# A change to a kernel

A Trainium2 kernel in Tile. Each change is traced through the code before it is run; then its result is given, and at the end why.

## The inputs

From the reference program:

~~~python
D_MODEL = 1024
BATCH = 1
SEQ = 1024
DEPTH = 2
N_MIXERS = 2
CONV_WIDTH = 3
HEAD_DIM = 64
N_Q_HEADS = D_MODEL // HEAD_DIM
N_KV_HEADS = 4
GROUP = N_Q_HEADS // N_KV_HEADS
WINDOW = 128
BLOCK = 128
D_FF = ((8 * D_MODEL // 3 + 255) // 256) * 256
QKV_WIDTH = (N_Q_HEADS + 2 * N_KV_HEADS) * HEAD_DIM
N_CONV_LAYERS = (DEPTH + 1) // 2
N_ATTN_LAYERS = DEPTH // 2
EPS = 1e-6
kernel_name = "hybrid_shortconv_swa_sink_alibi_swiglu"
_drawn_inputs = setup_inputs
def setup_inputs(seed: int = 0) -> dict:
    key = jax.random.key(seed)
    ks = jax.random.split(key, 14)
    f32 = jnp.float32
    d = D_MODEL
    def w(k, shape, fan_in):
        return jax.random.normal(k, shape, f32) * (fan_in ** -0.5)
    return {
        "x": jax.random.normal(ks[0], (BATCH, SEQ, d), f32),
        "conv_w_in": w(ks[1], (N_CONV_LAYERS, d, 3 * d), d),
        "conv_w": w(ks[2], (N_CONV_LAYERS, CONV_WIDTH, d), CONV_WIDTH),
        "conv_w_out": w(ks[3], (N_CONV_LAYERS, d, d), d),
        "attn_w_qkv": w(ks[4], (N_ATTN_LAYERS, d, QKV_WIDTH), d),
        "attn_q_gain": 1.0 + 0.05 * jax.random.normal(ks[5], (N_ATTN_LAYERS, HEAD_DIM), f32),
        "attn_k_gain": 1.0 + 0.05 * jax.random.normal(ks[6], (N_ATTN_LAYERS, HEAD_DIM), f32),
        "attn_sinks": 0.5 * jax.random.normal(ks[7], (N_ATTN_LAYERS, N_Q_HEADS), f32),
        "attn_w_o": w(ks[8], (N_ATTN_LAYERS, N_Q_HEADS * HEAD_DIM, d), N_Q_HEADS * HEAD_DIM),
        "norm_mixer": 1.0 + 0.05 * jax.random.normal(ks[9], (DEPTH, d), f32),
        "norm_ffn": 1.0 + 0.05 * jax.random.normal(ks[10], (DEPTH, d), f32),
        "ffn_w_gate_up": w(ks[11], (DEPTH, d, 2 * D_FF), d),
        "ffn_w_down": w(ks[12], (DEPTH, D_FF, d), D_FF),
    }
def setup_inputs(seed=0):
    import zlib
    import numpy as np
    out = dict(_drawn_inputs(seed))
    spreads = {}
    factors = {'attn_q_gain': 6.288, 'attn_k_gain': 6.275, 'attn_sinks': 200.0}
    for name, (base, spread) in spreads.items():
        noise = np.random.default_rng([zlib.crc32(name.encode()), seed]).standard_normal(out[name].shape)
        drawn = base * np.exp(spread * noise) if base else spread * noise
        out[name] = __import__('jax').numpy.asarray(drawn.astype(out[name].dtype))
    for name, factor in factors.items():
        out[name] = (out[name] * factor).astype(out[name].dtype)
    return out
~~~

## The kernel

This version passes the check below. Parts that the changes do not touch are left out, as marked.

~~~python
import heapq
from collections import deque
from contextlib import ExitStack
from types import SimpleNamespace
import concourse.bass as bass
import concourse.tile as tile
from concourse import mybir
from concourse._compat import with_exitstack
F32 = mybir.dt.float32
F32R = mybir.dt.float32r
AF = mybir.ActivationFunctionType
ALU = mybir.AluOpType
P = 128
D = 1024
T = 1024
NK = D // P
NB = T // P
HD = 64
NH = 16
DFF = 2816
NF = DFF // P
# ... lines 22 to 24 left out
NKV = 4
# ... lines 26 to 28 left out
C_GAIN = 0
# ... lines 30 to 39 left out
SUB = P // 2
# ... lines 41 to 45 left out
KEYS_AS_PAIR = 4
# ... lines 47 to 51 left out
KINDS = 7
SUMS = {2: 3, 3: 0, 5: 2, 6: 1}
GROUP = 4
HALF = T // 2
# ... lines 56 to 61 left out
def trunk_kernel(ctx: ExitStack, tc: tile.TileContext, xT, small, w_in, w_out, w_q, w_v, w_o, w_gu, w_dn, out):
    nc = tc.nc
    sb = ctx.enter_context(tc.tile_pool(name="sb", bufs=1))
    pm = ctx.enter_context(tc.tile_pool(name="pm", bufs=1, space=bass.MemoryType.PSUM))
    dve, act, pool, pe = nc.vector, nc.scalar, nc.gpsimd, nc.tensor
    uid = [0]
    def slot(tag, shape=(P, D), dtype=F32, bufs=1):
        uid[0] += 1
        return sb.tile(list(shape), dtype, tag=tag, name=f"{tag}_{uid[0]}", bufs=bufs)
# ... lines 71 to 74 left out
        return pm.tile([P, 512], F32, tag=tag, name=f"{tag}_{uid[0]}", bufs=4 if tag == "acc" else 1)
    def plain(ap):
        return ap.bitcast(F32)
# ... lines 78 to 107 left out
    def load_w(src, n, hi_eng=act, lo_eng=dve):
# ... lines 109 to 130 left out
    def product(ps, w, operands, n=None):
# ... lines 132 to 138 left out
        for src, c in ps.parts:
# ... lines 140 to 145 left out
        slot(tag, bufs=2)
# ... lines 147 to 156 left out
    def finish_x(stage, m, first, hi_eng=act, ss_eng=pool, parts=1):
# ... lines 158 to 180 left out
        act.activation(y, t, AF.Exp, scale=-0.5)
# ... lines 182 to 195 left out
        ps = bank("P3")
# ... lines 197 to 200 left out
    def token_r_rows():
# ... lines 202 to 204 left out
        hi, lo = slot("G3", dtype=F32R), slot("G4", dtype=F32R)
        m, t, rb = slot("G2"), slot("G5"), slot("G0")
# ... lines 207 to 221 left out
        for src, c in ps.parts:
# ... lines 223 to 225 left out
        ps = Acc()
# ... lines 227 to 231 left out
    def conv_layer(follow):
# ... lines 233 to 247 left out
        ps = bank("P3")
# ... lines 249 to 277 left out
        line = Line()
        at = line.at
        line.end = -2 * 18 * MM
# ... lines 281 to 283 left out
        rows = [None, None]
        r = {}
        def mean():
# ... lines 287 to 323 left out
        plan_ = [("bx", 1), ("bx", 2), ("bx", 3), ("cc", 2), ("bx", 4), ("bx", 5), ("cc", 4), ("bx", 6), ("bx", 7), ("cc", 6)]
# ... lines 325 to 336 left out
        def keep(name, ps, tag, t):
            it = {}
            def copy(i):
                if not it:
                    it["x"] = slot(tag)
                act.copy(it["x"][:, halves[i]], ps.half(i))
# ... lines 343 to 345 left out
        def scale(h, m):
# ... lines 347 to 352 left out
        def part(p, odd, h):
# ... lines 354 to 393 left out
        def taps(j, h, u_of, t):
            w = [cst[:, C_CONV + i * NK + j : C_CONV + i * NK + j + 1] for i in range(NCONV)]
            c = halves[h]
            def first():
# ... lines 398 to 413 left out
        def unit_product(u, k, tag, direct):
# ... lines 415 to 424 left out
            else:
                raw_of = {
# ... lines 427 to 502 left out
        def unit_weights(u, t):
# ... lines 504 to 511 left out
            def first():
# ... lines 513 to 574 left out
        C_OF = {0: (0, 0), 1: (0, 0), 2: (0, 1), 3: (1, 1), 4: (1, 0), 5: (1, 1), 6: (0, 1)}
# ... lines 576 to 580 left out
        def out_product(u, k):
# ... lines 582 to 587 left out
            odd, h = C_OF[k]
            return get, 2 * u + odd, h
        def lead_in(done):
# ... lines 591 to 638 left out
            first = {}
# ... lines 640 to 690 left out
    class Line:
# ... lines 692 to 696 left out
        def at(self, t, f, *args):
            self.n += 1
            heapq.heappush(self.heap, (t, self.n, f, args))
        def work(self, n, f, *args):
            self.parts.append((self.end, f, args))
            self.end += n * MM
# ... lines 703 to 725 left out
    def added_sums(dst, parts, line, t, gap):
        def copy(i):
            if isinstance(parts[i], list):
                for j, part in enumerate(parts[i]):
                    nc.sync.dma_start(dst[i][j], part)
            else:
                nc.sync.dma_start(dst[i], parts[i])
# ... lines 733 to 736 left out
        for i, (to, of) in enumerate(((0, 2), (2, 3), (3, 0), (1, 3))):
# ... lines 738 to 748 left out
    def sums_in_place(it, i=0, n=2):
        raw = it["raw"]
# ... lines 751 to 760 left out
    def split_steps(out_hi, out_lo, raw, lo_eng=dve):
# ... lines 762 to 765 left out
    def split_steps_of_minus(out_hi, out_lo, raw, lo_eng=dve):
# ... lines 767 to 770 left out
    def scheme(line, ring_tags, before=None):
        at = line.at
        units = {}
        def rooms(tags):
# ... lines 775 to 790 left out
        raws = before.raws if before else {"n": 0}
# ... lines 792 to 796 left out
        def split_granule(it, raw_of, n, room, t, lo_eng=dve):
            def hi():
                w, it["tag"] = room()
                it["w"] = w
                raw = raw_of()
                it["steps"] = split_steps(w[:, 0, 0 : n * P], w[:, 1, 0 : n * P], raw, lo_eng)
                it["steps"][0]()
            at(t, hi)
            at(t + 0.8, lambda: it["steps"][1]())
# ... lines 806 to 817 left out
        def ring_granule(n, ops_of, j, bank_of, start, stop, src=None, raw_of=None, room=None, split=True, lo_eng=dve, lead=LEAD):
            it = {}
            t = line.end
            if src is not None:
                at(t - lead - 7.0, load_raw, it, src, n)
                raw_of = lambda: it["raw"]
# ... lines 824 to 835 left out
        return SimpleNamespace(
            units=units,
            rooms=rooms,
            ring=ring,
            raws=raws,
            ring_room=ring_room,
            load_raw=load_raw,
            split_granule=split_granule,
# ... lines 844 to 849 left out
        def put(k, p, src, t, lo_eng=dve, minus=False):
# ... lines 851 to 861 left out
    def channel_mixer(layer, next_stage, src_of, operands, raw_tags, extra_tags, keep_tags, slots, begin_with=(), first_w=None, line=None, lead_in=None, before=None, follow=None):
        line = line or Line()
        at = line.at
# ... lines 865 to 870 left out
        units, rooms, ring, ring_room = tools.units, tools.rooms, tools.ring, tools.ring_room
        load_raw, split_granule, granule_work = tools.load_raw, tools.split_granule, tools.granule_work
# ... lines 873 to 883 left out
                    it["steps"] = split_steps(it["w"].hi[:, c], it["w"].lo[:, c], it["w"].raw[:, c])
# ... lines 885 to 903 left out
        def tail_part(h, m, ks):
# ... lines 905 to 908 left out
            for k in ks:
                def three(k=k):
                    hi, lo = w()
# ... lines 912 to 926 left out
        def tail_done(h, m, t):
            c = slice(h * HALF, h * HALF + HALF)
            aside = layer == 0 and h == 1 and m % 2
            first = (h, aside) not in begun
# ... lines 931 to 951 left out
        def half_chain(h, t):
            v = {}
            def mean():
# ... lines 955 to 958 left out
            def guess():
# ... lines 960 to 972 left out
        def scale(h, m):
            c = slice(h * HALF, h * HALF + HALF)
            g0 = C_GAIN + (1 if layer == 0 else 3) * NK
            g = cst[:, g0 + m : g0 + m + 1]
            dve.scalar_tensor_tensor(X[m][:, c], X[m][:, c], g, units["rows", h], ALU.mult, ALU.mult)
# ... lines 978 to 1019 left out
        for odd in (0, 1):
# ... lines 1021 to 1083 left out
        def unit_product(u, k, tag, direct):
# ... lines 1085 to 1099 left out
            else:
                raw_of = {
# ... lines 1102 to 1190 left out
        def unit_weights(u, t):
# ... lines 1192 to 1198 left out
            def first():
# ... lines 1200 to 1215 left out
        def next_operand(m, h, t):
# ... lines 1217 to 1222 left out
            def lo():
# ... lines 1224 to 1226 left out
            at(t + 0.9, lo)
        def down_product(u, k, granules):
# ... lines 1229 to 1240 left out
            t = line.end
            m, h = {0: (m1, 0), 1: (m1, 0), 2: (m1, 1), 3: (m2, 1), 4: (m2, 0), 5: (m2, 1), 6: (m1, 1)}[k]
            c = slice(h * HALF, h * HALF + HALF)
            op = ALU.subtract if k in (3, 4, 6) else ALU.add
# ... lines 1245 to 1250 left out
            first = (k, u) in ((1, 0), (5, 0))
            def square():
                sq = slot(f"s{h}", (P, HALF)) if first else slot("WL", (P, HALF), bufs=2)
                act.activation(sq, X[m][:, c], AF.Square)
                if first:
# ... lines 1256 to 1259 left out
            if not first:
# ... lines 1261 to 1264 left out
        steady_begins = line.end
        steady(GROUP, 0)
        steady(GROUP, 1)
        begin = line.end + 7 * (NF - GROUP) * unit - 2 * unit
        for u in range(GROUP, NF):
            more = u + 1 < NF
            unit_weights(u, line.end)
# ... lines 1272 to 1288 left out
        if layer == 0:
            first_added_sums(1, line, begin + 10.0, 18.0)
            for i, (u, n) in enumerate(((0, 2), (2, 2), (KEYS_AS_PAIR, 1))):
# ... lines 1292 to 1297 left out
        staging = deque(["G10", "G11"])
        at(begin - 5 * unit, staging.append, "G8")
        at(begin + 8.5, staging.append, "G9")
        def load_hidden(k, i, t, t_split):
            n = min(2, PAIRS - 2 * i)
            it = {}
            def load():
                it["tag"] = staging.popleft()
                it["raw"] = slot(it["tag"], (P, 2, HALF))[:, 0:n]
                nc.sync.dma_start(it["raw"], hidden[layer][i][k, 0:n].rearrange("j p c -> p j c"))
            def hi():
                o = HB[k][i] = slot(slots2[k][i], (P, 2, 2, HALF), F32R)
                split = split_steps_of_minus if k in (4, 6) else split_steps
                it["steps"] = split(o[:, 0:n, 0, :], o[:, 0:n, 1, :], it["raw"])
                it["steps"][0]()
            def lo():
                it["steps"][1]()
                staging.append(it["tag"])
            at(t, load)
            at(t_split, hi)
            at(t_split + 1.2, lo)
        for i, d in enumerate((7.6, 7.0, 4.7, 4.2, 3.2, 1.6)):
            load_hidden(0, i, begin - d * unit, begin - (d - 2.2) * unit)
        for k in range(1, KINDS):
            s = begin + GROUP * down * k
# ... lines 1323 to 1327 left out
        for m, d in ((0, 1.0), (2, 1.5), (1, 2.0), (3, 2.5), (4, 17.0), (6, 20.0), (5, 22.0), (7, 22.5)):
            at(begin + d, load_x, m)
# ... lines 1330 to 1332 left out
        assert abs(line.end - begin - GROUP * down) < 1e-3
        for k in range(1, KINDS):
            if k == KINDS - 1 and next_stage is not None:
                t = line.end
                for i, (m, h) in enumerate([(m, 0) for m in range(NK)] + [(m, 1) for m in range(1, NK, 2)]):
# ... lines 1338 to 1346 left out
    def after_silu(op):
        issue_behind(op, state["silu"], "of use to the attention layer only")
    def attention_layer():
        line = yield
        at = line.at
        begin = line.end
# ... lines 1353 to 1356 left out
        def constants():
            dve.tensor_scalar(sinks, sinks, -1.0, None, ALU.mult)
            dve.scalar_tensor_tensor(qkg, qkg, 1.0 / HD**0.5, cst[:, C_KG : C_KG + 1], ALU.mult, ALU.mult)
# ... lines 1360 to 1364 left out
        def head_mean(st):
            m = slot("hr_m", (P, NB, 2), bufs=2)
            dve.scalar_tensor_tensor(
                m,
                st[:, 0 : 2 * NB].rearrange("p (b h) -> p b h", h=2),
                1.0 / HD,
# ... lines 1371 to 1379 left out
        def head_guess(y, inv):
            act.activation(y, y, AF.Exp, scale=-0.5)
# ... lines 1382 to 1389 left out
        it = {}
# ... lines 1391 to 1393 left out
        def operand_sums(p, tags, t):
            s = {}
            even, odd = 2 * p, 2 * p + 1
            ge, go = (cst[:, C_GAIN + 2 * NK + m : C_GAIN + 2 * NK + m + 1] for m in (even, odd))
            mo = minus_gain[:, odd : odd + 1]
            def first():
                if len(tags) == 2:
                    s["tiles"] = [slot(tag, (P, 2, 2, HALF), F32R) for tag in tags]
                    s["t"] = [a[:, i] for a in s["tiles"] for i in (0, 1)]
                else:
                    s["t"] = [slot(tag, (P, 2, HALF), F32R) for tag in tags]
                summed[p] = s["t"]
                if not workspace:
                    rooms_ = [slot(tag) for tag in ("G7", "G4")]
# ... lines 1408 to 1410 left out
                act.activation(s["b12"], X[even][:, hi_half], AF.Copy, scale=ge)
            def sum_(i):
                raw = s["raw"]
                of, g, less = (
                    (X[even][:, lo_half], ge, s["b12"]),
                    (X[odd][:, hi_half], mo, raw[0]),
                    (X[odd][:, hi_half], go, s["b12"]),
                    (X[odd][:, lo_half], mo, raw[1]),
                )[i]
                dve.scalar_tensor_tensor(raw[i], of, g, less, ALU.mult, ALU.subtract)
            def hi(i):
                act.copy(s["t"][i][:, 0], s["raw"][i])
            def lo(i):
                dve.tensor_tensor(s["t"][i][:, 1], s["raw"][i], plain(s["t"][i][:, 0]), ALU.subtract)
            def store_one(i):
                nc.gpsimd.dma_start(q_ops[p, i], plain(s["t"][i]).rearrange("p j c -> p (j c)"))
            def store(i):
                dst = q_ops[p, 2 * i : 2 * i + 2].rearrange("k p c -> p k c")
                nc.gpsimd.dma_start(dst, plain(s["tiles"][i]).rearrange("p k j c -> p k (j c)"))
            at(t, first)
            for n, i in enumerate((0, 2, 1, 3)):
                at(t + 0.7 + 0.7 * n, sum_, i)
                at(t + 1.45 + 0.7 * n, hi, i)
                at(t + 3.5 + 0.7 * n, lo, i)
            for i in (0, 1) if len(tags) == 2 else range(4):
                at(t + 6.4, store if len(tags) == 2 else store_one, i)
        def project_v(q):
            ps = []
            for i in range(4):
                if i % 2 == 0:
                    pb = bank("acc")
                ps.append(pb[:, (i % 2) * 256 : (i % 2) * 256 + 256])
                t = slice((4 * q + i) * P, (4 * q + i + 1) * P)
                for k in range(NK):
                    wh, wl = it["wv"][k // 4]
                    c = slice((k % 4) * 256, (k % 4) * 256 + 256)
                    pe.matmul(ps[i], xs[k][:, 0, t], wh[:, c], start=k == 0, stop=False)
# ... lines 1448 to 1462 stand in the diff
            copy = act.copy if eng is act else eng.tensor_copy
            copy(wide.rearrange("p (b h d) -> p b h d", b=4, h=2), y.unsqueeze(3).to_broadcast([P, 4, 2, HD]))
        def turn_blocks(pb, wide):
            for b in range(4):
                t = slice(b * P, (b + 1) * P)
# ... lines 1468 to 1473 left out
        def score_buffers():
            g2 = slot("G2")
            s_bufs.append(slot("s0", (P, 2, 2 * P)))
# ... lines 1477 to 1480 left out
        def keys_and_values():
# ... lines 1482 to 1486 left out
            def split_v(q):
                raw = it["wv", q].raw
                hi, lo = (slot(f"G{8 + 2 * i + q}", dtype=F32R) for i in (0, 1))
                dve.tensor_copy(hi, raw)
                dve.tensor_tensor(lo, raw, plain(hi), ALU.subtract)
                it.setdefault("wv", []).append((hi, lo))
            t = begin
# ... lines 1494 to 1501 left out
            def mean():
# ... lines 1503 to 1510 left out
                dve.tensor_scalar(m, it["ps"][:, 0:NB], 1.0 / D, EPS, ALU.mult, ALU.add)
                dve.tensor_scalar(it["eps"], m, EPS, None, ALU.mult)
                rsqrt(it["r"], m, (P, NB))
            def part(g, e, i):
                if g not in kz:
                    kz[g] = pair_slot(f"A{g}"), pair_slot(f"A{g + 2}")
                hi, lo = kz[g]
                raw = key_raw[g]
                rows, rest = (slice(x * HD, (x + 1) * HD) for x in (e, 1 - e))
                if i == 0:
# ... lines 1521 to 1529 stand in the diff
                    it["v", q] = project_v(q)
                line.work(51, f)
            project_values(0)
            line.work(4, mean)
            at(line.end + 0.05, token_rows)
            project_values(1)
            operand_sums(3, ("G8", "G10", "G9", "G11"), line.end + 0.1)
# ... lines 1537 to 1546 left out
        seq = [(KEYS_AS_PAIR, k) for k in KEY_ORDER] + [(u, k) for u in range(NK // 2) for k in QUERY_ORDER]
        n_first = 2 * KINDS
        rooms = {}
        even_raw = {}
        last_raw = {}
        def pair_rooms():
            wr = slot("WR", (P, 2, 4 * P), bufs=2)
            rooms["held"] = slot("WR", (P, 2, HALF), bufs=2)
# ... lines 1555 to 1568 stand in the diff
                src = {0: w_q[0, u][:, 0], 1: w_q[0, u][:, 1], 4: w_q[1, u][:, 1]}
                src = src[k] if k in src else q_sums[SUMS[k], u][:, 0 : 4 * P]
                nc.sync.dma_start(raw_room(j), src)
            elif j == len(seq):
                nc.sync.dma_start(raw_room(j).rearrange("p (k c) -> p k c", c=P), w_o[0][:, 0 : len(early), :])
        def split_granule(j, hi_eng=dve, lo_eng=pool):
            g, raw = gran_room(j), raw_room(j)
            act.copy(g[:, 0], raw) if hi_eng is act else hi_eng.tensor_copy(g[:, 0], raw)
            lo_eng.tensor_tensor(g[:, 1], raw, plain(g[:, 0]), ALU.subtract)
        def bank_of(u, k):
            four = rooms["banks"]
            return four[2] if k in (4, 5, 6) else four[(u + 1) % 2 if k != 1 else u % 2]
# ... lines 1581 to 1587 stand in the diff
        def raw_of_odd(u):
            if u == KEYS_AS_PAIR:
                if 1 not in key_raw:
                    key_raw[1] = slot("G4")
                return key_raw[1], None
            if u + 1 < NK // 2:
                return rooms["odd"], None
# ... lines 1595 to 1598 left out
        def finish(u, k, soon):
            held = lambda i: rooms["held"][:, i]
            even = lambda h: raw_of_even(u)[:, halves_of[h]]
            odd = lambda h: raw_of_odd(u)[0][:, halves_of[h]]
            ps = lambda: bank_of(u, k)
            if k == 0:
                soon(lambda: act.copy(held(1), ps()))
            if k == 5:
                soon(lambda: act.activation(held(0), ps(), AF.Copy, scale=-1.0))
            if k == 2:
                soon(lambda: act.copy(even(1), ps()))
            if k == 6:
                soon(lambda: dve.tensor_tensor(even(1), ps(), even(1), ALU.add))
# ... lines 1612 to 1619 stand in the diff
            return xs[2 * p + (k != 0)][:, :, halves_of[k == 6]]
        def three(j, p, x):
            u, k = seq[j]
            ps, g = bank_of(u, k), gran_room(j)
            c = slice(p * P, (p + 1) * P)
            begin, end = k in (0, 1, 4, 5) and p == 0, p == NK // 2 - 1
            for i, (w, b) in enumerate(((0, 0), (0, 1), (1, 0))):
                pe.matmul(ps, g[:, w, c], x[:, b, :], start=begin and i == 0, stop=end and i == 2, skip_group_check=True)
                yield
        def first_pairs():
            begins = {}
            at(begin + 1.0, pair_rooms)
            s = {}
            def squares(g, h):
                if h == 0:
                    s["side", g] = slot(f"G{5 + g}")
                c = halves_of[h]
                act.activation(s["side", g][:, c], key_raw[g][:, c], AF.Square)
            def stats(g):
                s["st", g] = bank("P3")
                head_stats(s["st", g], s["side", g], 0, NB)
# ... lines 1641 to 1643 left out
            def guess(g):
                s["t", g] = head_guess(s["y", g], None)
            def newton(g):
                head_newton(s["y", g], s["t", g], s["m", g])
            def wide(g, q):
                spread(act, s["side", g][:, halves_of[q]], s["y", g][:, 4 * q : 4 * q + 4, :])
            def rows(g, q):
                s["rows"] = bank("P3")
                turn_blocks(s["rows"], s["side", g][:, halves_of[q]])
            def scale(g, q):
                raw = key_raw[g][:, halves_of[q]]
                dve.scalar_tensor_tensor(raw, raw, qkg, s["rows"], ALU.mult, ALU.mult)
            def all_of(steps):
                for _ in steps:
# ... lines 1658 to 1662 left out
            def stats_work(g):
                line.work(4, stats, g)
                t = line.end
                at(t + 0.1, log, g)
                at(t + 0.9, guess, g)
                at(t + 1.6, newton, g)
                for q in (0, 1):
                    at(t + 2.4 + 0.6 * q, wide, g, q)
# ... lines 1671 to 1724 stand in the diff
                act.activation(t["side"][h], t["raw"][:, h * 512 : h * 512 + 512], AF.Square)
            def stats_of():
                t["st"] = bank(pos["free"])
                for h in (0, 1):
                    head_stats(t["st"], t["side"][h], 4 * h, 4)
            def mean():
                t["m"] = head_mean(t["st"])
                t["y"] = head_log(t["m"])
            def guess():
                t["t"] = head_guess(t["y"], cst[:, C_INVS + 2 * i : C_INVS + 2 * i + 2])
            def newton():
                head_newton(t["y"], t["t"], t["m"])
            def halves(e):
                rows = [slice(0, HD), slice(HD, P)]
                return rows[e], rows[1 - e]
            def raw_half(h, rows):
                return t["raw"][rows, h * 512 : h * 512 + 512].rearrange("p (s q) -> p s q", q=SUB)
            def part_hi(h, e):
                rows, _ = halves(e)
                if h == 0 and e == 0:
# ... lines 1745 to 1756 stand in the diff
                (first + 0.5, [lambda: squares(1)]),
                (1.5 + first, [stats_of, mean]),
                (2 + first, [guess, newton]),
                (rows[0] - 1.5, [lambda: wide_of(0)]),
                (rows[0] - 0.5, [lambda: wide_of(1)]),
                (rows[0], [lambda: rows_of(0)]),
                (rows[1], [lambda: rows_of(1)]),
                (rows[1], [lambda: part_hi(0, 0), lambda: part_hi(0, 1)]),
                (rows[1] + 0.5, [lambda: part_lo(0, 0)]),
                (rows[1] + 1, [lambda: part_lo(0, 1)]),
                (rows[1] + 1.5, [lambda: part_hi(1, 0), lambda: part_hi(1, 1), lambda: part_lo(1, 0)]),
# ... lines 1768 to 1774 stand in the diff
            s = 2 * b + sub
            k0 = max(s - 2, 0) * SUB
            return k0, (s + 1) * SUB - k0
        def scores(i, b):
            hi, lo = kz[i // 4]
            g = i % 2
            ps = bank("P0").rearrange("p (e c) -> p e c", e=2)
            for sub in (0, 1):
# ... lines 1783 to 1786 left out
                pe.matmul(ps[:, sub, 0:n], q, lo[:, g, kc], start=False, stop=True)
            S[i, b] = {"ps": ps}
        def maxima(i, b):
# ... lines 1790 to 1794 left out
            for sub in (0, 1):
                _, n = sub_keys(b, sub)
                end = (3 + sub) * SUB
                live = s[:, sub, end - n : end]
# ... lines 1799 to 1809 left out
                u["live"].append(live)
                u["mx"].append(mx)
        def exponents(i, b):
# ... lines 1813 to 1815 left out
            for sub in (0, 1):
                live = u["live"][sub]
                den = sums[i // 2, b // 4][:, (2 * b + sub) % 8, i % 2 : i % 2 + 1]
                act.activation(live, live, AF.Exp, bias=u["mx"][sub], scale=-1.0, accum_out=den)
# ... lines 1820 to 1827 left out
        def turn_hi(i, b):
            ps = PT[i, b]
            both = slot(f"G{b % 2}", (P, 2, 2, 2, P), F32R)
            f = key_blocks(b)[0]
            act.copy(both[:, 0, f:], ps[:, f:])
            PT[i, b] = (ps, both)
        def turn_lo(i, b):
            ps, both = PT[i, b]
            f = key_blocks(b)[0]
            dve.tensor_tensor(both[:, 1, f:], ps[:, f:], plain(both[:, 0, f:]), ALU.subtract)
        def values(i, b):
# ... lines 1839 to 1844 left out
            for n, kb in enumerate(kbs):
                blk = b - 1 + kb
                first, last = n == 0, n == len(kbs) - 1
                vb = v[blk // 4][:, blk % 4, g].rearrange("p l d -> p (l d)")
                pe.matmul(ps, vb, th[:, kb], start=first, stop=False)
                pe.matmul(ps, vb, tl[:, kb], start=False, stop=last)
            p = i // 2
            if b == 0 and i % 2 == 0:
                if p < 2:
                    for h in (0, 1):
                        O[p, h] = slot(f"G{8 + 2 * p + h}", (P, 2, HALF))
                else:
                    both = slot(("A2", "XS6")[p - 2], (P, 2, 2, HALF))
                    O[p, 0], O[p, 1] = both[:, 0], both[:, 1]
            PV[i, b] = ps
        def keep_o(i, b):
            ps = PV.pop((i, b))
            rows = slice((i % 2) * HD, (i % 2 + 1) * HD)
            o = O[i // 2, b // 4][rows, :, (b % 4) * P : (b % 4 + 1) * P].rearrange("p e (s q) -> p s e q", q=SUB)
            ps = ps.rearrange("p s (e q) -> p s e q", q=SUB)
            act.copy(o, ps[0:HD])
            dve.tensor_tensor(o, ps[HD:P], o, ALU.add)
        def divide_steps(p, h, k):
            it = {}
            def sink():
                t = least[p, h]
                tiles = sinks[:, 2 * p : 2 * p + 2]
                pool.tensor_tensor(t, t, tiles.unsqueeze(1).to_broadcast([P, 8, 2]), ALU.subtract)
                act.activation(t, t, AF.Exp)
                pool.tensor_tensor(sums[p, h], sums[p, h], t, ALU.add)
            def wide():
# ... lines 1876 to 1878 left out
                it["wide"] = slot("s1", (P, HALF))
                spread(pool, it["wide"], d[:, 4 * k : 4 * k + 4, :])
# ... lines 1881 to 1883 left out
            def scale():
                c = slice(k * 2 * P, (k + 1) * 2 * P)
                o = O[p, h][:, :, c].rearrange("p e (s q) -> p s e q", q=SUB)
                dve.tensor_tensor(o, o, it["ps"].rearrange("p (s e q) -> p s e q", s=4, q=SUB), ALU.mult)
            return wide, rows, scale, sink
        due = {}
        divisions = {}
        for p in range(NK // 2):
            for h in (0, 1):
                for k in (0, 1):
                    *steps, sink = divide_steps(p, h, k)
                    divisions[p, h, k] = wide, rows, scale = steps
                    n = 16 * p + 16 + 6 * h + 2 * k
                    if k == 0:
                        due.setdefault(n - 4, []).append(sink)
                    due.setdefault(n - 2, []).append(wide)
                    due.setdefault(n, []).extend([rows, scale])
# ... lines 1901 to 1905 left out
        agenda = {}
        def plan(d, f):
            agenda.setdefault(pos["step"] + d, []).append(f)
        def planned_early():
            for f in agenda.pop(pos["step"] - 0.5, []):
                f()
        def planned():
            for f in agenda.pop(pos["step"], []):
                f()
            pos["step"] += 1
        def step(work, full=True):
# ... lines 1917 to 1920 left out
            def piece():
                next(work, None)
# ... lines 1923 to 1940 left out
        def split_o(i, tag, d):
            o_split[i] = pair_slot(tag)
            for h in (0, 1):
                hi, lo = split_o_half(i, h, pool)
                plan(d + h, hi)
                plan(d + h + 0.5, lo)
        def split_o_half(i, h, lo_eng):
            hi, lo = (o_split[i][:, j, h * HALF : h * HALF + HALF] for j in (0, 1))
            raw = lambda: O[i // 2, h][:, i % 2, :]
            return (
                lambda: act.copy(hi, raw()),
                lambda: lo_eng.tensor_tensor(lo, raw(), plain(hi), ALU.subtract),
            )
        early = list(range(EARLY))
        late = list(range(EARLY, NK))
        def soon(f):
            plan(-0.5 if pos["piece"] == 0 else 0, f)
        loads = [(k, p) for u, k in seq[n_first:] if k in STREAMED for p in range(NK // 2)]
# ... lines 1959 to 1969 stand in the diff
                k, p = loads[n]
# ... lines 1971 to 1985 stand in the diff
                    x = room(used["n"]) if streamed else part_of_x(k, p)
                    steps = three(j, p, x)
                    for i in range(3):
                        next(steps)
                        n += 1
# ... lines 1991 to 1993 left out
                        if i == 2 and p == NK // 2 - 1:
                            finish(u, k, soon)
                            if k == 1:
                                keep_q(2 * u, lambda u=u: raw_of_even(u))
                            if k == 4:
                                raw, side = raw_of_odd(u)
                                keep_q(2 * u + 1, lambda raw=raw: raw, side, later=3 if u + 1 < NK // 2 else 2)
                        if n % 7 in (2, 4, 5, 0):
                            yield
        keys_and_values()
        yield
        E = mybir.EngineType
        with tc.manual_schedule(engines={E.PE, E.Activation, E.DVE, E.Pool, E.SP}):
            rooms["banks"] = [bank("acc") for _ in range(4)]
# ... lines 2008 to 2018 stand in the diff
                for i, n in ((0, 36), (1, 39), (2, 41), (3, 43)):
                    if pos["n"] == n:
                        split_o(i, ("A0", "XS1", "XS3", "XS5")[i], 0)
                step(work)
            run(work)
            pos["values"] = None
            j = len(seq)
            w = SimpleNamespace(hi=gran_room(j)[:, 0], lo=gran_room(j)[:, 1])
# ... lines 2027 to 2029 left out
            for m in range(NK):
                acc = Acc()
                work = product(acc, w, o_split, len(early))
                for k in range(len(early)):
# ... lines 2034 to 2038 left out
                    if m == NK - 1 and k == 0:
                        for t, tag in ((NK - 2, "XS0"), (NK - 1, "XS2")):
                            o_split[t] = pair_slot(tag)
                            for i, f in enumerate(split_o_half(t, 0, dve)):
                                plan(0.5 + i, f)
                        for t, tag in enumerate(("WH", "WL")):
# ... lines 2045 to 2047 left out
                            for i, f in enumerate(split_steps(first_w[t]["w"][:, 0], first_w[t]["w"][:, 1], raw)):
                                plan(1 + t + 0.5 * i, f)
                    step(work, full=(k != REST or m in (2, 5)) and pos["n"] < NU + 3)
                    if m + 1 < NK and k in (1, 2):
                        w_next.split(2 * (k - 1), 2, act, pool)
                run(work)
                plan(0, lambda m=m, acc=acc: add_x(m, acc))
                w = w_next
            assert pos["n"] == NU + 3 and not todo
            while agenda:
# ... lines 2058 to 2060 left out
        for e in (0, 1):
            wide, rows, scale = divisions[NK // 2 - 1, 1, e]
            hi, lo = split_o_half(NK - 2 + e, 1, dve)
            begin_with += [(0.0 + 2.7 * e, wide), (2.6 + 2.5 * e, rows), (2.6 + 2.5 * e, scale), (6.5 + 1.2 * e, hi), (7.5 + 1.2 * e, lo)]
# ... lines 2065 to 2098 left out
def _small(inp):
# ... lines 2100 to 2105 left out
    for s, g in enumerate(gains):
# ... lines 2107 to 2116 left out
    c[:HD, C_HALF] = 1.0
    c[HD:, C_HALF + 1] = 1.0
# ... lines 2119 to 2122 left out
def _layout(inp):
    import numpy as np
    qkv = inp["attn_w_qkv"][0]
    rows = np.arange(NH * HD).reshape(NH, HD)
    q_cols = rows[HEADS].reshape(-1)
    o_rows = rows[HEADS].reshape(NK // 2, 2, 2, HD).transpose(0, 2, 1, 3).reshape(-1)
    qk = np.concatenate([qkv[:, q_cols], qkv[:, NH * HD : NH * HD + 256]], axis=1)
    wv = qkv[:, NH * HD + 256 :]
    return {
# ... lines 2132 to 2135 left out
        "w_q": _pair_tiles(qk).reshape(NK // 2 + 1, 2, P, 2, 4 * P).swapaxes(0, 1).copy(),
# ... lines 2137 to 2142 left out
def kernel(**inputs):
# ... lines 2144 to 2148 left out
    args = [
        nc.dram_tensor(f"in_{n}", arrays[n].shape, mybir.dt.from_np(arrays[n].dtype), kind="ExternalInput").ap()
        for n in _NAMES
    ]
    args.append(nc.dram_tensor("out_0", (D, T), F32, kind="ExternalOutput").ap())
# ... lines 2154 to 2157 left out
~~~

## The check

Each version is built for the chip and then run in the instruction-level simulator with its race detector on. The run must end, and the outputs must be finite and agree with the reference within bounds. A version can fail by a data race, a semaphore race, a deadlock, NaN or inf, wrong values, a read of memory that it has not written, or a refusal by the build. The simulator fills memory that was never written with NaN and refuses most reads of bytes that still belong to an earlier tile. Tile gives a tile its slot at its first write; tiles of one tag take their slots in the order in which the code first writes them, while other ready work may be reordered; a deadlock over slots is found when the kernel is built. The race detector takes semaphore waits and drains, with what follows from them, as order. Queue order serves between TensorE's matmuls and transposes, except in the row-tile case below; on another engine it does not order a compute instruction's write after an earlier compute instruction's read, whatever the distance. It also counts as data races, when nothing orders them, two engines on one PSUM bank and 32-partition quadrant, reads included; two matmuls from different row tiles of one tiling mode into one bank and quadrant; and two Pool instructions in which different Q7 cores both read or both write the same 16 partitions, the cores being counted from each operand's start partition. A wait on an engine's compute instruction covers its earlier compute instructions. Most reads of SBUF or PSUM bytes last written under another tensor's name are refused, padding included.

## Change 1, to the kernel above

~~~diff
--- before.py
+++ after.py
@@ -1448,15 +1448,17 @@
                     pe.matmul(ps[i], xs[k][:, 0, t], wl[:, c], start=False, stop=False)
                     pe.matmul(ps[i], xs[k][:, 1, t], wh[:, c], start=False, stop=k == NK - 1)
             return ps
-        def keep_v(q, i):
-            if True:
-                if i == 0:
-                    v.append(slot(f"A{4 + q}", (P, 4, NKV, 2, HD), F32R))
-                ps = it["v", q]
+        def keep_v(q, pair):
+            if pair == 0:
+                v.append(slot(f"A{4 + q}", (P, 4, NKV, 2, HD), F32R))
+            two = []
+            for i in (2 * pair, 2 * pair + 1):
+                src = it["v", q][i].rearrange("p (g d) -> p g d", d=HD)
                 rb = it["r"][:, 4 * q + i : 4 * q + i + 1]
-                hi, lo = v[q][:, i, :, 0, :], v[q][:, i, :, 1, :]
-                src = ps[i].rearrange("p (g d) -> p g d", d=HD)
+                two.append((v[q][:, i, :, 0, :], v[q][:, i, :, 1, :], src, rb))
+            for hi, lo, src, rb in two:
                 act.activation(hi, src, AF.Copy, scale=rb)
+            for hi, lo, src, rb in two:
                 dve.scalar_tensor_tensor(lo, src, rb, plain(hi), ALU.mult, ALU.subtract)
         kz = {}
         def spread(eng, wide, y):
@@ -1521,9 +1523,11 @@
                     act.copy(hi[rows, e, :], raw[rows, :])
                 elif i == 1:
                     dve.tensor_copy(hi[rest, e, :], raw[rows, :])
+                elif i == 2:
+                    eng = dve if (g, e) == (0, 0) else pool
+                    eng.tensor_tensor(lo[rows, e, :], raw[rows, :], plain(hi[rows, e, :]), ALU.subtract)
                 else:
-                    to = rows if i == 2 else rest
-                    dve.tensor_tensor(lo[to, e, :], raw[rows, :], plain(hi[rows, e, :]), ALU.subtract)
+                    act.copy(lo[rest, e, :], plain(lo[rows, e, :]))
             it["part"] = part
             def project_values(q):
                 def f():
@@ -1555,14 +1559,14 @@
             rooms["spare"] = slot("WH", (P, 2, HALF), F32R, bufs=2)
             rooms["odd"] = slot("WH", bufs=2)
             wl = [slot("WL", (P, 2, 4 * P), F32R, bufs=2) for _ in range(2)]
-            g0, g1 = (slot(f"G{i}", (P, 2, 4 * P)) for i in (0, 1))
-            rooms["raws"] = [x[:, i] for x in (wr, g0, g1) for i in (0, 1)]
+            g0 = slot("G0", (P, 2, 4 * P))
+            rooms["raws"] = [x[:, i] for x in (wr, g0) for i in (0, 1)]
             rooms["grans"] = wl + [rooms["spare"], slot("G2", (P, 2, 4 * P), F32R)]
             rooms["banks"] = [bank(f"P{i}") for i in range(3)]
         def raw_room(j):
-            return rooms["raws"][j % 6 if j < n_first else j % 2]
+            return rooms["raws"][j % 4 if j < n_first else j % 2]
         def gran_room(j):
-            return rooms["grans"][j % 4 if j < n_first else j % 2]
+            return rooms["grans"][j % 4 if j < n_first - 1 else 2 if j == n_first - 1 else j % 2]
         def load_granule(j):
             if j < len(seq):
                 u, k = seq[j]
@@ -1581,7 +1585,7 @@
         def raw_of_even(u):
             name = "key" if u == KEYS_AS_PAIR else "query"
             if name not in even_raw:
-                even_raw[name] = slot("G3" if u == KEYS_AS_PAIR else "G7")
+                even_raw[name] = slot("G1" if u == KEYS_AS_PAIR else "G7")
                 if u == KEYS_AS_PAIR:
                     key_raw[0] = even_raw[name]
             return even_raw[name]
@@ -1612,8 +1616,8 @@
             if k == 1:
                 soon(lambda: dve.tensor_tensor(even(0), ps(), held(1), ALU.add))
             if k == 3:
+                soon(lambda: act.activation(odd(0), ps(), AF.Copy, scale=-1.0))
                 soon(lambda: dve.tensor_tensor(odd(1), held(0), ps(), ALU.subtract))
-                soon(lambda: act.activation(odd(0), ps(), AF.Copy, scale=-1.0))
             if k == 4:
                 soon(lambda: dve.tensor_tensor(odd(0), odd(0), ps(), ALU.subtract))
         def part_of_x(k, p):
@@ -1671,54 +1675,63 @@
             def rows_work(g, q):
                 line.work(2, rows, g, q)
                 at(line.end + 0.05, scale, g, q)
+            first = keep_q(0, lambda: raw_of_even(0), steps=True)
             for j in range(n_first):
                 begins[j] = line.end
                 u, k = seq[j]
                 for p in range(NK // 2):
                     line.work(3, of_product, j, p)
+                    if p == 1 and j == 7:
+                        rows_work(0, 0)
+                    if p == 1 and j == 8:
+                        stats_work(1)
+                    if p == 1 and j == 10:
+                        rows_work(1, 1)
+                    if p == 1 and j == 12:
+                        line.work(4, first.stats)
+                        for d, f in ((0.1, first.mean), (0.9, first.guess), (1.6, first.newton), (2.4, first.wide0), (3.0, first.wide1)):
+                            at(line.end + d, f)
+                    if p == 2 and j == 13:
+                        line.work(2, first.rows0)
                 t = line.end
                 finish(u, k, lambda f, t=t: at(t + 0.05, f))
                 if j in (4, 6):
                     g = 0 if j == 4 else 1
                     for h in (0, 1):
                         at(t + 0.8 + 0.65 * h, squares, g, h)
-                if j in (5, 9):
-                    stats_work(0 if j == 5 else 1)
-                if j in (7, 8, 10, 11):
-                    rows_work(j // 10, (j - 7) % 3)
+                if j == 5:
+                    stats_work(0)
+                if j in (7, 9):
+                    rows_work(*{7: (0, 1), 9: (1, 0)}[j])
                 if j == 9:
-                    for i in range(4):
-                        at(t + 0.1 + 0.5 * i, keep_v, 0, i)
-                    for e in (0, 1):
-                        for i, d in enumerate((2.1, 2.1, 3.3, 4.6)):
-                            at(t + d + 3.3 * e, it["part"], 0, e, i)
+                    for i, d in enumerate((0.7, 0.06, 1.6, 3.1)):
+                        at(t + d, it["part"], 0, 0, i)
+                if j == 10:
+                    at(t + 0.8, first.squares1)
                 if j == 11:
-                    s["base"] = t
+                    at(t + 0.75, first.squares0)
+                    at(t + 3.0, keep_v, 0, 0)
             for j in range(n_first + 2):
                 if j < n_first:
-                    t = begins[j - 3] + 0.05 if j > 3 else begin + 14.0 + 2.4 * j
-                    at(t, split_granule, j, act, dve)
+                    t = begins[j - 3 + (j == n_first - 1)] + 0.05 if j > 3 else begin + 14.0 + 2.4 * j
+                    at(t, split_granule, j, act, pool if j > 10 else dve)
                 if j < 6:
-                    at(begin + 2.0 + 1.2 * j, load_granule, j)
+                    at(begin + (2.0 + 1.2 * j if j < 4 else 5.5 + 2.4 * j), load_granule, j)
                 else:
-                    at(begins[j - (6 if j < n_first else 4)] + 0.02, load_granule, j)
+                    at(begins[j - (6 if j < n_first else 4)] + (0.02 if j <= n_first else 1.0), load_granule, j)
             at(begins[n_first - 1] + 0.05, split_granule, n_first, act, dve)
+            at(begins[n_first - 1] + 1.0, split_granule, n_first + 1, act, pool)
             for n in range(4):
                 at(begins[4] + 3.0 * n, load_operand, n)
             at(begins[11] + 0.1, load_operand, 4)
             at(begins[13] + 0.1, score_buffers)
             pos["free"] = "P3"
-            def planned_from(d, f):
-                t = s["base"] + 1.3 * d
-                if t < line.end - 0.2:
-                    at(t, f)
-                else:
-                    agenda.setdefault(max(round((t - line.end) / 0.65) / 2, 0), []).append(f)
-            keep_q(0, lambda: raw_of_even(0), plan_=planned_from)
-        def keep_q(i, raw_of, side=None, later=0, plan_=None):
+            for d, f in ((0, first.hi0), (0, first.hi1), (0.5, first.lo0), (0.5, first.lo1), (1, first.rows1), (2, first.hi2), (2.5, first.hi3), (3, first.lo2), (4, first.lo3)):
+                agenda.setdefault(d, []).append(f)
+        def keep_q(i, raw_of, side=None, later=0, steps=False):
             t = {}
             def squares(h):
-                if h == 0:
+                if "raw" not in t:
                     t["raw"] = raw_of()
                     wide = slot(f"G{5 + i % 2}") if side is None else side
                     t["side"] = [wide[:, h * 512 : h * 512 + 512] for h in (0, 1)]
@@ -1745,12 +1758,34 @@
                     shape = (P, 8, 2, SUB)
                     Q[i] = [slot(f"G{3 + i % 2}", shape, F32R), slot(f"G{5 + i % 2}", shape, F32R)]
                 act.copy(Q[i][h][rows, :, e, :], raw_half(h, rows))
-            def part_lo(h, e):
+            def part_lo(h, e, eng=pool):
                 rows, rest = halves(e)
                 q = Q[i][h]
-                pool.tensor_tensor(q[rest, :, e, :], raw_half(h, rows), plain(q)[rows, :, e, :], ALU.subtract)
+                eng.tensor_tensor(q[rest, :, e, :], raw_half(h, rows), plain(q)[rows, :, e, :], ALU.subtract)
             rows_of = lambda h: scale_rows(t["raw"], t["side"][h], h, bank(pos["free"]))
             wide_of = lambda h: spread(pool, t["side"][h], t["y"][:, 4 * h : 4 * h + 4, :])
+            if steps:
+                shared = lambda h: spread(act, t["side"][h], t["y"][:, 4 * h : 4 * h + 4, :])
+                return SimpleNamespace(
+                    squares1=lambda: squares(1),
+                    squares0=lambda: squares(0),
+                    stats=stats_of,
+                    mean=mean,
+                    guess=guess,
+                    newton=newton,
+                    wide0=lambda: shared(0),
+                    wide1=lambda: shared(1),
+                    rows0=lambda: rows_of(0),
+                    rows1=lambda: rows_of(1),
+                    hi0=lambda: part_hi(0, 0),
+                    hi1=lambda: part_hi(0, 1),
+                    hi2=lambda: part_hi(1, 0),
+                    hi3=lambda: part_hi(1, 1),
+                    lo0=lambda: part_lo(0, 0),
+                    lo1=lambda: part_lo(0, 1, dve),
+                    lo2=lambda: part_lo(1, 0),
+                    lo3=lambda: part_lo(1, 1),
+                )
             first, rows = 1, (4.5, 5.5)
             for d, fs in (
                 (first, [lambda: squares(0)]),
@@ -1768,7 +1803,7 @@
                 (rows[1] + 2.5, [lambda: part_lo(1, 1)]),
             ):
                 for f in fs:
-                    (plan_ or plan)(d + later, f)
+                    plan(d + later, f)
         def key_blocks(b):
             return [1] if b == 0 else [0, 1]
         def sub_keys(b, sub):
@@ -1959,11 +1994,11 @@
         first_rooms = {}
         used = {"n": 0}
         def room(n):
-            if n >= 5 and n < 8:
+            if n >= 4 and n < 8:
                 if n not in first_rooms:
-                    first_rooms[n] = slot(("G10", "G11", "G9")[n - 5], (P, 2, HALF), F32R)
+                    first_rooms[n] = slot(("G8", "G10", "G11", "G9")[n - 4], (P, 2, HALF), F32R)
                 return first_rooms[n]
-            r = n if n < 5 else (n - 8) % 5
+            r = n if n < 4 else (n - 8) % 5
             return xs[2 * r][:, :, hi_half] if r < 4 else rooms["spare"]
         def load_operand(n):
             if n < len(loads):
@@ -1971,15 +2006,17 @@
                 src = q_ops[p, STREAMED.index(k)].rearrange("p (j c) -> p j c", c=HALF)
                 nc.sync.dma_start(plain(room(n)), src)
         def after_use(n):
-            if n < 5:
+            if n < 4:
                 load_operand(n + 8)
+            elif n == 4:
+                load_operand(12)
             elif n >= 8:
                 load_operand(n + 5)
         def work_of_pairs():
             n = 0
             for j in range(n_first, len(seq)):
                 u, k = seq[j]
-                plan(0, lambda j=j: split_granule(j + 1, dve, dve if j < n_first + 2 else pool))
+                plan(0, lambda j=j: split_granule(j + 1, dve, pool) if j > n_first else None)
                 load_granule(j + 2)
                 for p in range(NK // 2):
                     streamed = k in STREAMED
@@ -2008,11 +2045,11 @@
             pos["values"] = rooms["banks"][3]
             for n in (5, 6, 7):
                 load_operand(n)
-            for i in range(4):
-                plan(0.5 * i, lambda i=i: keep_v(1, i))
-            for e in (0, 1):
-                for i, d in enumerate((1.0, 1.0, 2.0, 3.0)):
-                    plan(d + 2 * e, lambda e=e, i=i: it["part"](1, e, i))
+            for d, q, pair in ((0.5, 1, 0), (3, 0, 1), (4, 1, 1)):
+                plan(d, lambda q=q, pair=pair: keep_v(q, pair))
+            for d, g, e in ((1.5, 0, 1), (4.5, 1, 0), (6.5, 1, 1)):
+                for i, dd in enumerate((0, 0, 1, 2.5)):
+                    plan(d + dd, lambda g=g, e=e, i=i: it["part"](g, e, i))
             keep_q(1, lambda: rooms["odd"], later=4)
             work = work_of_pairs()
             for _ in range(NB * (NK - 2)):
~~~

### Trace

1. The diff in order.
- `keep_v`: per pair instead of per block; reads "acc" PSUM, writes A4/A5.
- `part`: i=2 on Pool or DVE; i=3 becomes an ACT copy lo[rows] to lo[rest].
- `pair_rooms`: four raw rooms (WR, G0) instead of six; j=13 granule goes to the spare WH room.
- Key raw 0: G3 becomes G1.
- `finish` k=3: order of two ops swapped.
- `first_pairs`: stats, rows, splits and loads re-timed; `keep_q(0)` by steps.
- `keep_q`: slot guard, engine argument, namespace.
- `room`: n=4 moves from the spare to tag G8; `after_use` is adjusted.
- `work_of_pairs`: split of j+1 only for j>14.
- Manual part: `keep_v` at plans 0.5, 3, 4; key parts at 1.5, 4.5, 6.5.

2. Are raw rooms overwritten before their split? Loads 4 and 5 come at begin+15.1 and +17.5, splits 0 and 1 at +14.0 and +16.4. Load 8 at begins[2]+0.02 follows split 4 at begins[1]+0.05. Load 14 (room 0) at begins[10]+0.02 follows split 12 at begins[9]+0.05. Load 15 (room 1) at begins[11]+1.0 follows split 13 at begins[11]+0.05. Closed.

3. Granule rooms. j=13 takes room 2 at begins[11]+0.05; j=10 was its last user and its work ended at begins[11]. j=14 takes room 0 at begins[13]+0.05, after j=12. j=15 takes room 1 at begins[13]+1.0; its last user is now j=9. In the manual part j=15 plans split 16 into room 0, after j=14 has ended. The split of 15 is not repeated, because `j > n_first` excludes j=14. Closed.

4. `part`: lo[rows] is written by i=2 and read by i=3, same tile name; the order of calls is 2 then 3. The copied value equals the earlier raw[rows] minus hi[rows]. Pool reads and writes only SBUF, with equal start partitions. For g=0, e=0, both key scalings (work in j=7 and after j=7) precede j=9. Head i=1 needs e=1 of g=0 from unit 8; the part ends at plan 4. Closed.

5. `keep_v`: v[0] is appended after j=11, v[1] at plan 0.5, so list indices hold. Blocks 2 and 3 of v[0] are written at plan 3. Values of block 2 come later. Of the old acc banks, one is free before the manual part, the others after plans 0.5, 3 and 4. Bank 2 of the pairs is needed by k=5 or 6; the bank for values is needed later. The order inside `step` is left out, so this stays tight but open.

6. Room n=4 in G8. Who else writes G8? `O[p, h] = slot(f"G{8 + 2 * p + h}", ...)` gives O[0,0] tag G8, O[0,1] G9, O[1,0] G10, O[1,1] G11. The tag has one buffer. `load_operand(4)` is issued at begins[11]+0.1, so its tile is the earlier one; O[0,0] gets the slot only after every reader of room 4. When are those readers?

7. Which kinds are streamed? The sums B11-B12, B22-B12 and so on are four; `part_of_x` serves the other three: k=0 (even, low half), k=6 (odd, high half), and one kind on odd, low half. Kinds with single weights are 0, 1 and 4, and k=1 (second half of w_q[0]) pairs with odd low. So the streamed kinds are 2, 3, 4, 5, by the structure of the seven products; STREAMED itself is left out.

8. What is QUERY_ORDER? It is left out, but the diff bounds it. `squares1` follows j=10 and needs even(1), made by k=2 and k=6; k=2 continues the group begun by k=0, and k=6 the one begun by k=5 (`begin` is only for 0, 1, 4, 5). So j=7 to 10 are {0,2,5,6}, j=11 is k=1, then 3 and 4. Of the first four, only 2 and 5 are streamed. k=2 cannot come before 0, nor 6 before 5. Hence the first two granules cannot both be streamed: that would be 5 and 2 without 0. Operand n=4, first of the second streamed granule, belongs to the third granule at the earliest: its matmuls are number 25, 26, 27 of the manual work.

9. Which step is that? The work has 21 granules of 12 matmuls, 252; four yields per seven give 144 over NB*(NK-2)=48 steps, three per step. Yields fall at 2,4,5 | 7,9,11 | 12,14,16 | 18,19,21 | 23,25,26 | 28,30,32 | 33,35,37. So matmul 27, the last reader of room 4, is emitted in step 5. As a check on this count: room 7 in G9 is read by matmuls 34 to 36, in step 6, and O[0,1] in G9 is first written for block 4, at step 7 if `pos["n"]` starts at 0, which is left out. That would be the margin of the passing code.

10. When is O[0,0] first written? By `keep_o(0, 0)`: `act.copy(o, ps[0:HD])`. The assertion `pos["n"] == NU + 3` means that the last unit ends at offset at most 3, so keep_o(0,0) is emitted by step 3 if `pos["n"]` starts at 0. Under `manual_schedule` the engines keep the code's order. The Trainium skill's page on PSUM says that the ScalarE and VectorE queues are strict FIFO, and that MATMULs start and complete in program order.

11. The cycle. If keep_o(0,0) is in step 3, ACT stops there until G8 is released, which needs matmul 27 in step 5. On that count PE must before that issue values(0,1) of step 4, which reads `th`/`tl` from `both`, whose high part `turn_hi(0,1)` writes on ACT. Then values(0,2), by step 5, and the later turns also need ACT work behind the stopped copy. Likely ACT then waits for PE and PE for ACT.

12. Could the operand be read earlier? Only with more pieces in the first steps; the body of `step` is left out, but 144 yields over 48 steps and the G9 margin agree on three. G1 for the key raw: its last raw read is at plan 2.5, against the first turn_hi with odd b, around step 3 if `pos["n"]` starts at 0; tight then, and secondary.

13. Other places: k=3's swapped ops read one bank from two engines and write different halves, with dependencies kept. `squares` guarded by `"raw" not in t` allows squares(1) first. `lo1` on DVE reads raw and Q as before. These close.

14. Weighing: the G8 slot cycle between room 4 and O[0,0] holds for every QUERY_ORDER allowed by the printed lines and would be met while the kernel is built, before any run. The open orders in steps 5 and 12 would also be slot waits. The forecast is a deadlock over slots.

Verdict before the run: it deadlocks (chance of passing: 13 in 100).

### Result

The version passed the check. It also gave the right result on a Trainium2 chip.

## Why change 1 passed

A near version deadlocked:

~~~text
DeadlockException: Deadlock detected!
Tile G3_1198_8411 (needed by I-8413, InstTensorCopy from kernel.py::1760) is waiting for a slot of tag 'G3' of pool 'sb' (bufs=1); all of that tag's slots are held by G3_1162_8074.
Tile acc_1193_8397 (needed by I-8439, InstMatmult from kernel.py::1631) is waiting for a slot of tag 'acc' of pool 'pm' (bufs=4); all of that tag's slots are held by acc_1133_7787, acc_1152_7903, acc_1153_7952, acc_1191_8395.
If the tiles on a line above must be live at the same time, raise bufs= for their tag or give some of them another tag.
  line 2191, in kernel: with tile.TileContext(nc) as tc:
~~~

From that version to this one:

~~~diff
--- before.py
+++ after.py
@@ -1560,10 +1560,10 @@
             rooms["odd"] = slot("WH", bufs=2)
             wl = [slot("WL", (P, 2, 4 * P), F32R, bufs=2) for _ in range(2)]
-            g0, g1 = (slot(f"G{i}", (P, 2, 4 * P)) for i in (0, 1))
-            rooms["raws"] = [x[:, i] for x in (wr, g0, g1) for i in (0, 1)]
+            g0 = slot("G0", (P, 2, 4 * P))
+            rooms["raws"] = [x[:, i] for x in (wr, g0) for i in (0, 1)]
             rooms["grans"] = wl + [rooms["spare"], slot("G2", (P, 2, 4 * P), F32R)]
             rooms["banks"] = [bank(f"P{i}") for i in range(3)]
         def raw_room(j):
-            return rooms["raws"][j % 6 if j < n_first else j % 2]
+            return rooms["raws"][j % 4 if j < n_first else j % 2]
         def gran_room(j):
             return rooms["grans"][j % 4 if j < n_first - 1 else 2 if j == n_first - 1 else j % 2]
@@ -1586,5 +1586,5 @@
             name = "key" if u == KEYS_AS_PAIR else "query"
             if name not in even_raw:
-                even_raw[name] = slot("G3" if u == KEYS_AS_PAIR else "G7")
+                even_raw[name] = slot("G1" if u == KEYS_AS_PAIR else "G7")
                 if u == KEYS_AS_PAIR:
                     key_raw[0] = even_raw[name]
@@ -1717,7 +1717,7 @@
                     at(t, split_granule, j, act, pool if j > 10 else dve)
                 if j < 6:
-                    at(begin + 2.0 + 1.2 * j, load_granule, j)
+                    at(begin + (2.0 + 1.2 * j if j < 4 else 5.5 + 2.4 * j), load_granule, j)
                 else:
-                    at(begins[j - (6 if j < n_first else 4)] + 0.02, load_granule, j)
+                    at(begins[j - (6 if j < n_first else 4)] + (0.02 if j <= n_first else 1.0), load_granule, j)
             at(begins[n_first - 1] + 0.05, split_granule, n_first, act, dve)
             at(begins[n_first - 1] + 1.0, split_granule, n_first + 1, act, pool)
~~~

The riskiest move is the key part for g=0, e=1. It now stands at plans 1.5 to 4, so key raw 0 stays live into the manual part. Meanwhile `first.hi0` is put at agenda 0, and `part_hi` first writes Q[0] in `slot(f"G{3 + i % 2}", ...)`, tag G3.

What keeps this right is `slot("G1" if u == KEYS_AS_PAIR else "G7")`, with `pair_rooms` giving up G1. The last read of key raw 0 is the i=2 subtraction at plan 2.5. The next G1 tile is `both` of `turn_hi` for odd b, in step 7.

The near version kept key raw 0 in G3. Its I-8413, the `act.copy` into Q[0], waits for G3. One read that must release G3 is `act.copy(hi[rows, e, :], raw[rows, :])` at 1.5, later on the same ACT queue. `keep_v(1, 0)` at 0.5 starts with an ACT operation too, so it also stands behind it. The matmul I-8439 in `three` therefore finds no acc bank. Three of the four held tiles are likely those of `project_v` that await the three planned `keep_v` calls.

The rule comes from the message and the stated build behaviour: a slot must not need, for its release, an instruction behind its taker in a fixed order.

The G8 operand holds as well: its last reader is in step 5 if it is matmul 27, the earliest that step 8 allows, and `keep_o(0, 0)` comes in step 7, because `pos["n"]` starts at -4; `QUERY_ORDER` is not printed.

The trace in hindsight. Step 10 went wrong, not step 9 with its "144 over NB*(NK-2)=48 steps, three per step". It counted as if `pos["n"]` started at 0.

It starts at -4, in a line that is left out. `for i, n in ((0, 36), (1, 39), (2, 41), (3, 43))` splits O into XS1, XS3 and XS5 at 39, 41 and 43 of `pos["n"]`, which with that start are steps 43, 45 and 47 of the 48. With three yields a step the 144 end after 48 steps, 5.25 matmuls each. Matmul 27 then falls in step 5, and 34 to 36 in step 6, as step 9 said.

Step 11's cycle rests on `keep_o(0, 0)` in step 3 and falls, since it comes in step 7; so does the certainty in step 14. Step 10's bound from the assertion does not fix the step of `keep_o(0, 0)`. Step 12 took the G9 margin as support, but that margin also counts from 0.

Step 12 called G1 tight without closing it. No step compared the new life of key raw 0 with Q[0]'s first write in G3 at agenda 0, the place that decides the near version.

To carry over. When a tile's reads are moved later in a manually ordered schedule, find the next first write of its tag and check that no releasing read stands behind that write on the same engine. Take the step of interleaved work from where its counter starts, not from its offset alone.
